# A change to a kernel

A Trainium2 kernel in Tile. Each change is traced through the code before it is run; then its result is given, and at the end why.

## The inputs

From the reference program:

~~~python
D_MODEL = 1024
BATCH = 1
SEQ = 1024
DEPTH = 2
PE_DIM = 256
EPS = 1e-6
NEG = -1e30
F32 = jnp.float32
CHUNK = 128
RET_HEADS = 4
RET_DK = 128
RET_DV = 256
ML_HEADS = 4
ML_DK = 128
ML_DV = 256
ML_CONV = 4
ML_F_BIAS_LO = 3.0
ML_F_BIAS_HI = 6.0
AB_SIZES = (RET_HEADS * RET_DK, RET_HEADS * RET_DK, RET_HEADS * RET_DV, RET_HEADS * RET_DV,
            ML_HEADS * ML_DK, ML_HEADS * ML_DK, ML_HEADS * ML_DV, ML_HEADS, ML_HEADS,
            ML_HEADS * ML_DV, ML_HEADS * ML_DV)
AB_IN = sum(AB_SIZES)
AB_MIX = RET_HEADS * RET_DV + ML_HEADS * ML_DV
NSA_HEADS = 16
NSA_GROUPS = 4
NSA_HPG = NSA_HEADS // NSA_GROUPS
NSA_DH = 64
CMP_STRIDE = 16
CMP_LEN = 2 * CMP_STRIDE
CMP_HIDDEN = 128
SEL_BLOCK = 64
SEL_TOPN = 4
WINDOW = 512
Q_BLOCK = 64
NSA_W = NSA_HEADS * NSA_DH
NSA_KV = NSA_GROUPS * NSA_DH
S5_GROUPS = 32
S5_GROUP_CH = 16
S5_STATE = 64
S5_WIDTH = S5_GROUPS * S5_GROUP_CH
CD_IN = sum(CD_SIZES)
CD_MIX = NSA_W + S5_WIDTH
~~~

The reference program's inputs, by name, type and shape:

~~~text
x: float32 [1, 1024, 1024]
p: float32 [2, 1, 1024, 256]
norm_pre: float32 [2, 1024]
norm_post: float32 [2, 1024]
pe_proj: float32 [2, 256, 1024]
pe_gate: float32 [2, 1024, 1024]
ab_w_in: float32 [1, 1024, 7176]
ret_norm: float32 [1, 1024]
ml_conv_w: float32 [1, 4, 1024]
ml_conv_b: float32 [1, 1024]
ml_gate_b: float32 [1, 8]
ml_norm: float32 [1, 1024]
ab_w_out: float32 [1, 2048, 1024]
cd_w_in: float32 [1, 1024, 4656]
cmp_pos_k: float32 [1, 32, 64]
cmp_pos_v: float32 [1, 32, 64]
cmp_w1_k: float32 [1, 2048, 128]
cmp_w2_k: float32 [1, 128, 64]
cmp_w1_v: float32 [1, 2048, 128]
cmp_w2_v: float32 [1, 128, 64]
s5_a_re: float32 [1, 32, 64]
s5_a_im: float32 [1, 32, 64]
s5_log_dt: float32 [1, 32]
s5_b_re: float32 [1, 32, 64, 16]
s5_b_im: float32 [1, 32, 64, 16]
s5_c_re: float32 [1, 32, 16, 64]
s5_c_im: float32 [1, 32, 16, 64]
s5_d: float32 [1, 512]
s5_w_glu: float32 [1, 512, 1024]
cd_w_out: float32 [1, 1536, 1024]
~~~

## The kernel

This version passes the check below. Parts that the changes do not touch are left out, as marked.

~~~python
from contextlib import ExitStack
import numpy as np
import concourse.bass as bass
import concourse.tile as tile
from concourse import mybir
import concourse._compat as _compat
def _quiet(msg, *args, **kwargs):
    pass
_compat.warn_once_per_call_stack = _quiet
_compat.log.warn_once_per_call_stack = _quiet
FT = mybir.dt.float32
FR = mybir.dt.float32r
AF = mybir.ActivationFunctionType
OP = mybir.AluOpType
AX = mybir.AxisListType
PSUM = bass.MemoryType.PSUM
DRAM = bass.MemoryType.DRAM
S = 1024
D = 1024
NT = 8
NEG = -1e30
EPS = 1e-6
def shape_constants():
# ... lines 24 to 27 left out
    sc = 128 ** -0.5
# ... lines 29 to 44 left out
    tt = 128 * np.arange(8)[None, :, None] + q[:, :, None]
# ... lines 46 to 71 left out
    lay, off = {}, 0
# ... lines 73 to 77 left out
def body(tc, A, out, dbg=None):
    nc = tc.nc
    v, s, g, t = nc.vector, nc.scalar, nc.gpsimd, nc.tensor
    ctx = ExitStack()
    def pool(name, bufs=1, **k):
        return ctx.enter_context(tc.tile_pool(name=name, bufs=bufs, **k))
    cst = pool("cst")
    dram = pool("dram", space=DRAM)
    wraw = pool("wraw", 3)
    wsp = pool("wsp", 6)
    sm = pool("sm", 4)
    px_ = ExitStack()
    psA = px_.enter_context(tc.tile_pool(name="psA", bufs=3, space=PSUM))
    psB = px_.enter_context(tc.tile_pool(name="psB", bufs=5, space=PSUM))
# ... lines 92 to 97 left out
    ident = C("ident")
# ... lines 99 to 102 left out
    def row_ap(ap, n, p=128):
        return bass.AP(tensor=ap.tensor, offset=ap.offset, ap=[[0, p], [1, n]])
    def mm(o, l, r, start, stop, **k):
        t.matmul(o, l, r, start=start, stop=stop, **k)
    def load_w(w, segs, kt0, nk=2, gain=None, wp=None):
        n = sum(b for _, b in segs)
        raw = wraw.tile([128, 2, 512], FT, name="raw", tag="raw")
# ... lines 110 to 114 left out
        wp = wp or wsp
        hi = wp.tile([128, 2, 512], FR, name="whi", tag="whi")
        lo = wp.tile([128, 2, 512], FR, name="wlo", tag="wlo")
# ... lines 118 to 126 left out
    def chunk(w, segs, nkt=8, kt0=0, gain=None):
        return [load_w(w, segs, kt0 + 2 * k, 2, gain) for k in range(nkt // 2)]
    def proj_tok(ps, uT, i, ck, n, c0=0, nkt=8, start=True, stop=True):
        uh, ul = uT
        for k in range(nkt):
            wh, wl = ck[k // 2]
            wh, wl = wh[:, k % 2, c0:c0 + n], wl[:, k % 2, c0:c0 + n]
            a, b = uh(k, i), ul(k, i)
            mm(ps, a, wh, start and k == 0, False)
            mm(ps, a, wl, False, False)
            mm(ps, b, wh, False, stop and k == nkt - 1)
    def proj_col(ps, uT, half, ck, c0, m=128, nkt=8):
# ... lines 139 to 146 left out
    def act_tiles(p, name):
        hi = [p.tile([128, 8, 512], FR, name=f"{name}h{i}") for i in range(2)]
        lo = [p.tile([128, 8, 512], FR, name=f"{name}l{i}") for i in range(2)]
# ... lines 150 to 156 left out
    def transpose_split(x, i, hi, lo, nk=8, off=None):
        for k4 in range(0, nk, 4):
            ps = psB.tile([128, 512], FT, name="trp", tag="psB")
            for k in range(4):
                t.transpose(ps[:, k * 128:(k + 1) * 128], x[:, (k4 + k) * 128:(k4 + k + 1) * 128], ident)
            ps3 = ps.rearrange("p (k n) -> p k n", k=4)
            if off is None:
                h_, l_ = hi[:, k4:k4 + 4, :], lo[:, k4:k4 + 4, :]
            else:
                h_, l_ = hi[:, k4:k4 + 4, off:off + 128], lo[:, k4:k4 + 4, off:off + 128]
            s.activation(h_, ps3, AF.Copy)
            v.tensor_tensor(l_, ps3, h_.bitcast(FT), op=OP.subtract)
    def rstd_of(ms, n, scale, name):
        a = sm.tile([128, n], FT, name=name + "a", tag=name + "a")
        v.tensor_scalar(a, ms, scale, EPS, op0=OP.mult, op1=OP.add)
# ... lines 172 to 174 left out
    mixR = dram.tile([S, 1024], FT, name="mixR")
    mixM = dram.tile([S, 1024], FT, name="mixM")
    yD = dram.tile([S, D], FT, name="yD")
# ... lines 178 to 183 left out
    akD = dram.tile([64, S], FT, name="akD")
    zD = dram.tile([S, S], FT, name="zD")
    mixN = dram.tile([S, S], FT, name="mixN")
    mixS = dram.tile([128, 8, 512], FT, name="mixS")
    rho = cst.tile([128, 32], FT, name="rho")
    hD = [dram.tile([S, D], FT, name=f"hD{i}") for i in range(3)]
# ... lines 190 to 197 stand in the diff
    for i in range(NT):
        xt = p2.tile([128, D], FT, name="xt", tag="q")
        nc.scalar.dma_start(xt, xin[i * 128:(i + 1) * 128, :])
        u = p2.tile([128, D], FT, name="u", tag="k")
        ms = sm.tile([128, 1], FT, name="ms", tag="ms")
        s.activation(u, xt, AF.Square, accum_out=ms)
        r = rstd_of(ms, 1, 1.0 / D, "rs")
        v.scalar_tensor_tensor(u, xt, r, g0, op0=OP.mult, op1=OP.mult)
        transpose_split(u, i, uhi[i // 4], ulo[i // 4], off=(i % 4) * 128)
    dx = p2.tile([128, 4, 256], FT, name="dx", tag="oo").rearrange("p a b -> p (a b)")
    nc.scalar.dma_start(dx, A["consts"][:, NC0:NC0 + 1024])
    gL = [float((1.0 - 2.0 ** (-5.0 - h)) ** 128) for h in range(4)]
    def gate_z(z_ps, dst):
        th = sm.tile([128, 256], FT, name="th", tag="th")
        s.activation(th, z_ps, AF.Tanh, scale=0.5)
        v.scalar_tensor_tensor(dst, th, 1.0, z_ps, op0=OP.add, op1=OP.mult)
    def head_out(y, z, mv, rr, dst, col, c4):
        for c in range(4):
            v.tensor_scalar(y[:, c, :], y[:, c, :], mv[:, c, 0:1], rr[:, c:c + 1], op0=OP.subtract, op1=OP.mult)
        v.tensor_tensor(y, y, z, op=OP.mult)
        nc.sync.dma_start(dst[c4 * 128:(c4 + 4) * 128, col:col + 256].rearrange("(c p) e -> p c e", p=128), y)
    def retention_head(h):
        cA = chunk(W0, [(h * 128, 128), (512 + h * 128, 128)])
        qx = p2.tile([128, S], FT, name="qx", tag="q")
        kT = p2.tile([128, S], FT, name="kT", tag="k")
        xi = dx[:, 512 + h * 128:512 + (h + 1) * 128]
        for m in range(2):
            for half in range(2):
                ps = psA.tile([128, 512], FT, name="pj", tag="psA")
                proj_col(ps, uT, half, cA, m * 128)
                hs = slice(half * 512, (half + 1) * 512)
# ... lines 229 to 244 left out
        for c4 in range(0, NT, 4):
            kz = p2.tile([128, 4, 128], FT, name="kz", tag="kz")
            ps = psB.tile([128, 512], FT, name="ktp", tag="psB")
            for c in range(4):
                t.transpose(ps[:, c * 128:(c + 1) * 128], kT[:, (c4 + c) * 128:(c4 + c + 1) * 128], ident)
            v.tensor_scalar(kz, ps.rearrange("p (c n) -> p c n", c=4),
                            C("zeta")[:, h:h + 1], None, op0=OP.mult)
            y = p2.tile([128, 1028], FT, name="y", tag="y")[:, :1024].rearrange("p (c e) -> p c e", c=4)
            st = sm.tile([128, 4, 6], FT, name="st", tag="st")
            mv = sm.tile([128, 4, 2], FT, name="mv", tag="mv")
            for cc in range(4):
                c = c4 + cc
                cs = slice(c * 128, (c + 1) * 128)
                sp = psB.tile([128, 512], FT, name="scp", tag="psB")
                mm(sp[:, :128], kT[:, cs], qx[:, cs], True, True)
                sc = p2.tile([128, 128], FT, name="sc", tag="sc", bufs=3)
                v.tensor_tensor(sc, sp[:, :128], dx[:, h * 128:(h + 1) * 128], op=OP.mult)
                vc = vv[c // 4][:, cc, :256]
                yp = psB.tile([128, 512], FT, name="yp", tag="psB")
                mm(yp[:, :256], sc, vc, True, state is None)
                if state is not None:
                    mm(yp[:, :256], qx[:, cs], state[:, :256], False, True)
                s.activation(y[:, cc, :], yp[:, :256], AF.Copy)
                v.bn_stats(st[:, cc, :], y[:, cc, :])
                v.bn_aggr(mv[:, cc, :], st[:, cc, :])
                if c < NT - 1:
                    kp = psB.tile([128, 512], FT, name="kvp", tag="psB")
                    mm(kp[:, :256], kz[:, cc, :], vc, True, True)
                    ns = p2.tile([128, 257], FT, name="state", tag="state")
                    if state is None:
                        s.activation(ns[:, :256], kp[:, :256], AF.Copy)
                    else:
                        v.scalar_tensor_tensor(ns[:, :256], state[:, :256], gL[h], kp[:, :256],
                                               op0=OP.mult, op1=OP.add)
# ... lines 279 to 289 stand in the diff
    def mlstm_gates(ga):
        f = ga[:, :, 4:8]
        gn = p2.tile([128, 8, 36], FT, name="gn", tag="gn", bufs=1)
        g.memset(gn, 0.0)
        ab = sm.tile([128, 8, 4], FT, name="ab", tag="ab", bufs=1)
# ... lines 295 to 297 left out
        v.scalar_tensor_tensor(gn[:, :, 32:36], f, 0.0, ab, op0=OP.min, op1=OP.subtract)
        v.tensor_copy(gn[:, :, 0:4], ga[:, :, 0:4])
        bc = p2.tile([128, S], FT, name="bc", tag="q")
        rt = p2.tile([128, S], FT, name="rt", tag="k")
        me = p2.tile([36, S], FT, name="me", tag="me", bufs=1)
        mr, er = me[0:4, :], me[32:36, :]
        one = p2.tile([36, 128], FT, name="one", tag="one", bufs=1)
        v.memset(one, 1.0)
        g.memset(rt, 0.0)
        for c4 in range(0, NT, 4):
            ps = psB.tile([128, 512], FT, name="gtp", tag="psB")
            for c in range(4):
                t.transpose(ps[:36, c * 128:(c + 1) * 128], gn[:, c4 + c, :], ident)
            for c in range(4):
                k = slice((c4 + c) * 128, (c4 + c + 1) * 128)
                v.tensor_tensor_scan(bc[0:4, k], one[32:36, :], ps[32:36, c * 128:(c + 1) * 128], 0.0,
                                     op0=OP.mult, op1=OP.add)
            k = slice(c4 * 128, c4 * 128 + 512)
            v.tensor_tensor(rt[0:4, k], ps[0:4, :], bc[0:4, k], op=OP.subtract)
        for c in range(NT):
            k = slice(c * 128, (c + 1) * 128)
# ... lines 319 to 356 left out
        ps = psB.tile([128, 512], FT, name="spp", tag="psB")
# ... lines 358 to 362 left out
    def mlstm_head(h):
# ... lines 364 to 366 left out
        for m in range(2):
# ... lines 368 to 375 left out
            v.tensor_scalar(acc, xp[:, 3:3 + S], cw[:, 3, j:j + 1], cb[:, j:j + 1], op0=OP.mult, op1=OP.add)
            for k in (2, 1, 0):
                v.scalar_tensor_tensor(acc, xp[:, k:k + S], cw[:, k, j:j + 1], acc, op0=OP.mult, op1=OP.add)
            s.activation(xp[:, :S], acc, AF.Tanh, scale=0.5)
# ... lines 380 to 386 left out
        for i in range(NT):
            if i % 4 == 0:
                z.append(p2.tile([128, 4, 256], FT, name="z", tag="z"))
            ps = psA.tile([128, 512], FT, name="pj", tag="psA")
            n = 264 if h == 0 else 256
            proj_tok(ps[:, :n], uT, i, cZ, n)
# ... lines 393 to 400 left out
        for i in range(NT):
            if i % 4 == 0:
                vv.append(p2.tile([128, 4, 257], FT, name="vv", tag="vv", bufs=3))
                g.memset(vv[-1][:, :, 256:257], 1.0)
                oo.append(p2.tile([128, 4, 256], FT, name="oo", tag="oo"))
            ps = psA.tile([128, 512], FT, name="pj", tag="psA")
# ... lines 407 to 412 stand in the diff
            sel = C("hsel")[:, h * 128:(h + 1) * 128]
            ps = psB.tile([128, 512], FT, name="mb", tag="psB")
            mm(ps, sel[0:4], me[0:4, hs], True, True)
            dm = p2.tile([128, 4, 128], FT, name="dm", tag="dm")
            v.scalar_tensor_tensor(dm, ps.rearrange("p (c n) -> p c n", c=4), -1.0,
# ... lines 418 to 420 left out
            ps = psB.tile([128, 512], FT, name="eb", tag="psB")
            mm(ps, sel[32:36], me[32:36, hs], True, True)
            qx = p2.tile([128, 512], FT, name="qx", tag="qx", bufs=1)
            v.scalar_tensor_tensor(qx, qT[:, hs], 0.5, ps, op0=OP.mult, op1=OP.mult)
            kz = p2.tile([128, 4, 128], FT, name="kz", tag="kz")
            ps = psB.tile([128, 512], FT, name="ktp", tag="psB")
            for c in range(4):
                t.transpose(ps[:, c * 128:(c + 1) * 128], kT[:, (c4 + c) * 128:(c4 + c + 1) * 128], ident)
            for c in range(4):
                v.tensor_scalar(kz[:, c, :], ps[:, c * 128:(c + 1) * 128], wn[:, c4 + c, h:h + 1], None, op0=OP.mult)
            y = p2.tile([128, 1028], FT, name="y", tag="y")[:, :1024].rearrange("p (c e) -> p c e", c=4)
# ... lines 432 to 434 left out
            for cc in range(4):
                c = c4 + cc
                cs = slice(c * 128, (c + 1) * 128)
                sp = psB.tile([128, 512], FT, name="scp", tag="psB")
                mm(sp[:, :128], kT[:, cs], qT[:, cs], True, True)
                sc = p2.tile([128, 128], FT, name="sc", tag="sc", bufs=3)
                v.scalar_tensor_tensor(sc, sp[:, :128], 0.25 * DKS, dm[:, cc, :], op0=OP.mult, op1=OP.mult)
                vc = vv[c // 4][:, cc, :]
                yp = psB.tile([128, 512], FT, name="yp", tag="psB")
                mm(yp[:, :257], sc, vc, True, state is None)
                if state is not None:
                    mm(yp[:, :257], qx[:, cc * 128:(cc + 1) * 128], state, False, True)
                v.scalar_tensor_tensor(y[:, cc, :], oo[c // 4][:, cc, :], 1.0, yp[:, :256], op0=OP.add, op1=OP.mult)
                s.activation(dn[:, cc:cc + 1], yp[:, 256:257], AF.Copy)
                v.bn_stats(st[:, cc, :], y[:, cc, :])
                v.bn_aggr(mv[:, cc, :], st[:, cc, :])
                if c < NT - 1:
                    kp = psB.tile([128, 512], FT, name="kvp", tag="psB")
                    mm(kp[:, :257], kz[:, cc, :], vc, True, True)
                    ns = p2.tile([128, 257], FT, name="state", tag="state")
                    if state is None:
                        s.activation(ns, kp[:, :257], AF.Copy)
# ... lines 457 to 462 stand in the diff
            v.tensor_scalar(dn, dn, 0.5, None, op0=OP.mult)
            va = sm.tile([128, 4], FT, name="va", tag="va")
            v.tensor_tensor(va, dn, dn, op=OP.mult)
            v.tensor_tensor(va, va, mv[:, :, 1], op=OP.mult)
            rr = rstd_of(va, 4, 1.0, "hn")
            v.tensor_tensor(rr, rr, dn, op=OP.mult)
# ... lines 469 to 509 stand in the diff
        s.activation(jk, y, AF.Square, accum_out=ms)
        r = rstd_of(ms, 1, 1.0 / D, "rs")
        x = pw.tile([128, D], FT, name="xr", tag="xr", bufs=2)
        nc.scalar.dma_start(x, resid[i * 128:(i + 1) * 128, :])
        v.scalar_tensor_tensor(y, y, r, gpost, op0=OP.mult, op1=OP.mult)
        v.tensor_tensor(y, y, x, op=OP.add)
        nc.sync.dma_start(dst[i * 128:(i + 1) * 128, :], y)
    def gate_stage(pw, layer, ext, src, dst, nxt=None):
# ... lines 518 to 557 stand in the diff
        C1 = 6.28125
# ... lines 559 to 581 stand in the diff
        s.activation(ml, ml, AF.Exp)
        for dst, turn, add in ((pi, 0.0, 0.0), (pr, 0.25, float(np.pi / 2))):
            v.tensor_scalar(q, tn, float(1.0 / PI2), turn, op0=OP.mult, op1=OP.add)
            v.tensor_scalar(q, q, 12582912.0, -12582912.0, op0=OP.add, op1=OP.add)
            v.scalar_tensor_tensor(dst, q, -C1, tn, op0=OP.mult, op1=OP.add)
            v.scalar_tensor_tensor(dst, q, -C2, dst, op0=OP.mult, op1=OP.add)
            if add:
                v.tensor_scalar(dst, dst, add, None, op0=OP.add)
            v.tensor_scalar(dst, dst, 3.1415925, -3.1415925, op0=OP.min, op1=OP.max)
            s.activation(dst, dst, AF.Sin)
        c8, s8 = tl("c8", 32), tl("s8", 32)
        v.tensor_copy(c8, pr[:, :, 8])
        v.tensor_scalar(s8[0:64], pi[0:64, :, 8], 1.0, None, op0=OP.mult)
        v.tensor_scalar(s8[64:128], pi[64:128, :, 8], 1.0, None, op0=OP.mult)
        v.tensor_copy(rho, ml[:, :, 8])
        tt(pr, pr, ml, OP.mult)
        tt(pi, pi, ml, OP.mult)
        vr, vi = p.tile([128, 32, 8], FT, name="vr"), p.tile([128, 32, 8], FT, name="vi")
# ... lines 600 to 605 stand in the diff
        tt(l2, l2, tq, OP.add)
        v.reciprocal(l2, l2)
        v.tensor_scalar(a1, pr[:, :, 1], -1.0, None, op0=OP.add)
        tt(cr, a1, ar, OP.mult)
        tt(tq, pi[:, :, 1], ai, OP.mult)
        tt(cr, cr, tq, OP.add)
        tt(cr, cr, l2, OP.mult)
        tt(ci, pi[:, :, 1], ar, OP.mult)
        tt(tq, a1, ai, OP.mult)
        tt(ci, ci, tq, OP.subtract)
        tt(ci, ci, l2, OP.mult)
        B, JB = p.tile([128, 32, 16], FT, name="B5"), p.tile([128, 32, 16], FT, name="JB")
        bre, bim = (A[n][0].rearrange("g p c -> p g c") for n in ("s5_b_re", "s5_b_im"))
        nc.gpsimd.dma_start(B[0:64], bre)
        nc.gpsimd.dma_start(B[64:128], bim)
        nc.gpsimd.dma_start(JB[0:64], bim)
# ... lines 622 to 628 stand in the diff
        tt(bb, bb, tb, OP.add)
# ... lines 630 to 635 stand in the diff
            for k, dst in enumerate((cc, jc)):
                cn = p.tile([128, 128], FT, name="cn", tag="cn")
                rows = slice(m * 128, (m + 1) * 128)
                nc.gpsimd.dma_start(cn[:, 0:64], (cre, cim)[k][rows, :])
                nc.gpsimd.dma_start(cn[:, 64:128], (cim, cre)[k][rows, :])
                ps = psB.tile([128, 512], FT, name="ctp", tag="psB")
                t.transpose(ps[:, :128], cn, ident)
                d = dst[:, m * 8:(m + 1) * 8, :]
# ... lines 644 to 734 stand in the diff
    vl = p3.tile([128, 8, S], FR, name="vl")
    def acc1(x):
        def f(k, i=None, half=None, l=None):
            if l is not None:
                return x[:, k, l::8]
            if half is not None:
                return x[:, k, half * 512:(half + 1) * 512]
            return x[:, k, i * 128:(i + 1) * 128]
        return f
# ... lines 744 to 754 stand in the diff
        px_.close()
        ctx.close()
        return
    W1 = A["cd_w_in"][0]
    def proj_perm(ps, uT, l, ck, n):
        uh, ul = uT
        for k in range(8):
# ... lines 762 to 764 left out
            mm(ps, a, wh, k == 0, False)
            mm(ps, a, wl, False, False)
            mm(ps, b, wh, False, k == 7)
    with ExitStack() as e:
        ps5 = e.enter_context(tc.tile_pool(name="ps5", bufs=1, reuse_waits="tile"))
        pb = e.enter_context(tc.tile_pool(name="pb", bufs=2, reuse_waits="tile"))
        Sn = ps5.tile([128, 32, 8, 16], FT, name="Sn")
        ck = chunk(W1, [(3632, 512)])
        for l in range(8):
            ps = psA.tile([128, 512], FT, name="pj", tag="psA")
            proj_perm(ps, uT, l, ck, 512)
            s.activation(Sn[:, :, l, :], ps.rearrange("p (g c) -> p g c", g=32), AF.Copy)
        ck = chunk(W1, [(4144, 512)])
        for l in range(8):
            ps = psA.tile([128, 512], FT, name="pj", tag="psA")
            proj_perm(ps, uT, l, ck, 512)
            z5 = pb.tile([128, 512], FT, name="z5", tag="z5")
            s.activation(z5, ps, AF.Tanh, scale=0.5)
# ... lines 783 to 833 left out
        for l in range(8):
            hi = pb.tile([128, 4, 128], FR, name="yhi", tag="yhi")
            lo = pb.tile([128, 4, 128], FR, name="ylo", tag="ylo")
# ... lines 837 to 843 left out
            th = pb.tile([128, 512], FT, name="th5", tag="th5")
# ... lines 845 to 857 left out
    def const_load(p, name, dst=None):
        o, n = LAY[name]
        x = dst if dst is not None else p.tile([128, n], FT, name="c_" + name)
        nc.scalar.dma_start(x, A["consts"][:, o:o + n])
        return x
    with ExitStack() as e:
        pc = e.enter_context(tc.tile_pool(name="pc", bufs=1, reuse_waits="tile"))
        pd = e.enter_context(tc.tile_pool(name="pd", bufs=2, reuse_waits="tile"))
# ... lines 866 to 870 left out
        for kv in range(2):
# ... lines 872 to 874 left out
            for m in range(2):
                for half in range(2):
# ... lines 877 to 879 left out
                    for b in range(2):
                        src = ps[b * 64:(b + 1) * 64, :]
# ... lines 882 to 925 left out
        for gg in range(4):
            for half in range(2):
                ps = psA.tile([128, 512], FT, name="pj", tag="psA")
                proj_col(ps, uT, half, ck, gg * 128)
                hi = pd.tile([128, 512], FR, name="ksh", tag="ksh")
                lo = pd.tile([128, 512], FR, name="ksl", tag="ksl")
# ... lines 932 to 957 left out
        for c in range(2):
            ck = chunk(W1, [(512 * c, 512)])
            for m in range(4):
                for half in range(2):
# ... lines 962 to 964 left out
                    for b in range(2):
                        src = ps[b * 64:(b + 1) * 64, :]
# ... lines 967 to 973 left out
    with ExitStack() as e:
        n1 = e.enter_context(tc.tile_pool(name="n1", bufs=1, reuse_waits="tile"))
        n2 = e.enter_context(tc.tile_pool(name="n2", bufs=2, reuse_waits="tile"))
        pS = e.enter_context(tc.tile_pool(name="pS", bufs=3, space=PSUM, reuse_waits="tile"))
        pT = e.enter_context(tc.tile_pool(name="pT", bufs=2, space=PSUM, reuse_waits="tile"))
        pV = e.enter_context(tc.tile_pool(name="pV", bufs=2, space=PSUM, reuse_waits="tile"))
        pC = e.enter_context(tc.tile_pool(name="pC", bufs=1, space=PSUM, reuse_waits="tile"))
# ... lines 981 to 990 left out
        def split(dst_shape, ps, tag, bufs):
            hi = n2.tile([128, 512], FR, name=tag + "h", tag=tag + "h", bufs=bufs)
            lo = n2.tile([128, 512], FR, name=tag + "l", tag=tag + "l", bufs=bufs)
# ... lines 994 to 996 left out
        def group(gg):
            K = []
            for b in range(2):
                kh = wsp.tile([128, 2, 512], FR, name="kh", tag="whi").rearrange("p a b -> p (a b)")
                kl = wsp.tile([128, 2, 512], FR, name="kl", tag="wlo").rearrange("p a b -> p (a b)")
                vt = wsp.tile([128, 2, 512], FR, name="vt", tag=("whi", "wlo")[b]).rearrange("p a (i d) -> p (a i) d", d=128)
                rows = slice(64 * b, 64 * b + 64)
# ... lines 1004 to 1010 left out
        def head(gg, i):
            rows = slice(i * 128, (i + 1) * 128)
# ... lines 1013 to 1024 left out
            sc = n2.tile([128, 4, 64], FT, name="scc", tag="scc")
# ... lines 1026 to 1057 left out
            ps = pC.tile([128, 512], FT, name="ct", tag="pc")
            for h in range(4):
                t.transpose(ps[:w, h * 128:(h + 1) * 128], sc[:, h, :w], ident)
            hi, lo = split(w, ps, "pth", 3)
            ps = pC.tile([128, 512], FT, name="co", tag="pc")
            for h in range(4):
                hs = slice(h * 128, (h + 1) * 128)
# ... lines 1065 to 1068 left out
        def scores(K, q2, q3, i, b, mask0, sums):
            nk = 128 * (i + 1) if b == 0 else 128 * min(i + 1, 5)
# ... lines 1071 to 1074 left out
            for h in range(4):
                pr = n2.tile([128, (S, 640)[b]], FT, name="pr", tag=f"pr{b}", bufs=(7, 7)[b])
                nm = n2.tile([128, 2], FT, name="nm", tag="nm", bufs=8)
                for c, (x, y) in enumerate(cuts):
                    ps = pS.tile([128, 512], FT, name="sc", tag="sc")
# ... lines 1080 to 1088 left out
        def values(K, P, k0, nk, o6, b):
            acc = pV.tile([128, 512], FT, name="av", tag="av")
            n = nk // 128
            for k in range(n):
                ps = pT.tile([128, 512], FT, name="pt", tag="pt")
                for h in range(4):
                    t.transpose(ps[:, h * 128:(h + 1) * 128], P[h][:, k * 128:(k + 1) * 128], ident)
                hi, lo = split(128, ps, "pth", 3)
# ... lines 1097 to 1108 left out
        for n, (gg, i) in enumerate(units):
            rows = slice(i * 128, (i + 1) * 128)
            cols = slice(256 * gg, 256 * gg + 256)
# ... lines 1112 to 1117 left out
            q2, q3, o6, mg = hs_.pop(n)
# ... lines 1119 to 1135 left out
            nc.sync.dma_start(mixN[rows, cols], zt)
    if dbg is not None and dbg["stop"] in ("nsa", "mix1"):
        nc.sync.dma_start(dbg["o"][:, :1024], mixN)
        if dbg["stop"] == "mix1":
            nc.sync.dma_start(dbg["o"][:, 1024:], mixS.rearrange("k l c -> (k l) c"))
        ctx.close()
        return
    qx_ = ExitStack()
    psA = qx_.enter_context(tc.tile_pool(name="psA2", bufs=3, space=PSUM, reuse_waits="tile"))
# ... lines 1145 to 1151 stand in the diff
        def sink_s(i, hf, ps):
            y = pq.tile([128, 512], FT, name="yr", tag="yr", bufs=3)
            s.activation(y, ps, AF.Copy)
            nc.sync.dma_start(yD[i * 128:(i + 1) * 128, hf * 512:(hf + 1) * 512], y)
        out_stage(pq, mixS.rearrange("k l c -> (k l) c"), W2, 8, ext, None, sink_s, nkt=4)
        ys1 = {}
        def sink_n(i, hf, ps):
            if hf == 0:
                ys1[i] = pq.tile([128, D], FT, name="y1", tag="y1", bufs=2)
                nc.scalar.dma_start(ys1[i], yD[i * 128:(i + 1) * 128, :])
            hs = slice(hf * 512, (hf + 1) * 512)
            v.tensor_tensor(ys1[i][:, hs], ys1[i][:, hs], ps, op=OP.add)
            if hf:
# ... lines 1165 to 1171 stand in the diff
    ctx.close()
_INS = {
    "x": (1, 1024, 1024), "p": (2, 1, 1024, 256), "norm_pre": (2, 1024), "norm_post": (2, 1024),
    "pe_proj": (2, 256, 1024), "pe_gate": (2, 1024, 1024), "ab_w_in": (1, 1024, 7176), "ret_norm": (1, 1024),
    "ml_conv_w": (1, 4, 1024), "ml_conv_b": (1, 1024), "ml_gate_b": (1, 8), "ml_norm": (1, 1024),
    "ab_w_out": (1, 2048, 1024), "cd_w_in": (1, 1024, 4656), "cmp_pos_k": (1, 32, 64), "cmp_pos_v": (1, 32, 64),
    "cmp_w1_k": (1, 2048, 128), "cmp_w2_k": (1, 128, 64), "cmp_w1_v": (1, 2048, 128), "cmp_w2_v": (1, 128, 64),
    "s5_a_re": (1, 32, 64), "s5_a_im": (1, 32, 64), "s5_log_dt": (1, 32), "s5_b_re": (1, 32, 64, 16),
# ... lines 1180 to 1182 left out
def kernel(**inputs):
# ... lines 1184 to 1187 left out
    arrays, A = {}, {}
    for name, shape in list(_INS.items()) + [("consts", CONST.shape)]:
# ... lines 1190 to 1192 left out
        A[name] = nc.dram_tensor(f"in_{name}_dram", a.shape, mybir.dt.from_np(a.dtype), kind="ExternalInput").ap()
    out = nc.dram_tensor("out_0_dram", (1, S, D), mybir.dt.float32, kind="ExternalOutput").ap()
    with _tile.TileContext(nc) as tc:
        body(tc, A, out[0])
    r = _run(nc, [arrays], core_ids=[0])
    return r.results[0]["out_0_dram"]
~~~

## The check

Each version is built for the chip and then run in the instruction-level simulator with its race detector on. The run must end, and the outputs must be finite and agree with the reference within bounds. A version can fail by a data race, a semaphore race, a deadlock, NaN or inf, wrong values, a read of memory that it has not written, or a refusal by the build. The simulator fills memory that was never written with NaN and refuses most reads of bytes that still belong to an earlier tile. Tile gives a tile its slot at its first write; tiles of one tag take their slots in the order in which the code first writes them, while other ready work may be reordered; a deadlock over slots is found when the kernel is built.

## Change 1, to the kernel above

~~~diff
--- before.py
+++ after.py
@@ -190,8 +190,9 @@
     W0 = A["ab_w_in"][0]
     xin = A["x"][0]
     ph1 = ExitStack()
-    p1 = ph1.enter_context(tc.tile_pool(name="p1", bufs=1, reuse_waits="tile"))
-    p2 = ph1.enter_context(tc.tile_pool(name="p2", bufs=2, reuse_waits="tile"))
+    ph2 = ExitStack()
+    p1 = ph1.enter_context(tc.tile_pool(name="p1", bufs=1, side="right", reuse_waits="tile"))
+    p2 = ph2.enter_context(tc.tile_pool(name="p2", bufs=2, reuse_waits="tile"))
     uT, uhi, ulo = act_tiles(p1, "u")
     g0 = p2.tile([128, 1028], FT, name="g0", tag="y")[:, :D]
     nc.sync.dma_start(g0, row_ap(A["norm_pre"][0], D))
@@ -279,11 +280,18 @@
                     state = ns
             rr = rstd_of(mv[:, :, 1], 4, 1.0, "hn")
             head_out(y, z[c4 // 4], mv, rr, mixR, h * 256, c4)
-    cw = cst.tile([128, 4, 8], FT, name="cw")
-    cb = cst.tile([128, 8], FT, name="cb")
-    for k in range(4):
-        nc.gpsimd.dma_start(cw[:, k, :], A["ml_conv_w"][0, k].rearrange("(j p) -> p j", p=128))
-    nc.gpsimd.dma_start(cb, A["ml_conv_b"][0].rearrange("(j p) -> p j", p=128))
+    cols = cst.tile([128, 56], FT, name="cols")
+    cw, cb, gn0 = cols[:, 0:32].rearrange("p (k j) -> p k j", k=4), cols[:, 32:40], cols[:, 40:56]
+    rows_ = p2.tile([64, 128], FT, name="rows", tag="sc", bufs=3)
+    for o, n, x in ((0, 32, A["ml_conv_w"][0].rearrange("k (j p) -> (k j) p", p=128)),
+                    (32, 8, A["ml_conv_b"][0].rearrange("(j p) -> j p", p=128)),
+                    (40, 8, A["ret_norm"][0].rearrange("(j p) -> j p", p=128)),
+                    (48, 8, A["ml_norm"][0].rearrange("(j p) -> j p", p=128))):
+        nc.scalar.dma_start(rows_[o:o + n, :], x)
+    ps = psB.tile([128, 512], FT, name="colp", tag="psB")
+    t.transpose(ps[:, :56], rows_[:56, :], ident[:56, :56])
+    v.tensor_copy(cols[:, 0:40], ps[:, 0:40])
+    v.tensor_scalar(gn0, ps[:, 40:56], 0.5, None, op0=OP.mult)
     gb = cst.tile([128, 8], FT, name="gb")
     nc.gpsimd.dma_start(gb, row_ap(A["ml_gate_b"][0], 8))
     DKS = 128 ** -0.5
@@ -407,6 +415,7 @@
             proj_tok(ps, uT, i, cB, 512)
             s.activation(vv[-1][:, i % 4, :256], ps[:, :256], AF.Copy)
             s.activation(oo[-1][:, i % 4, :], ps[:, 256:], AF.Tanh, scale=0.5)
+        yield
         state = None
         for c4 in range(0, NT, 4):
             hs = slice(c4 * 128, c4 * 128 + 512)
@@ -457,6 +466,7 @@
                     else:
                         v.scalar_tensor_tensor(ns, state, spb[:, h, c:c + 1], kp[:, :257], op0=OP.mult, op1=OP.add)
                     state = ns
+                yield
             v.scalar_tensor_tensor(dn, dn, -1.0, dn, op0=OP.mult, op1=OP.max)
             v.tensor_tensor(dn, dn, em[:, c4:c4 + 4, h], op=OP.max)
             v.reciprocal(dn, dn)
@@ -469,41 +479,54 @@
             head_out(y, z[c4 // 4], mv, rr, mixM, h * 256, c4)
     for h in range(4):
         retention_head(h)
-    for h in range(4):
-        mlstm_head(h)
-    if dbg is not None and dbg["stop"] == "mix":
-        nc.sync.dma_start(dbg["o"][:, :1024], mixR)
-        nc.sync.dma_start(dbg["o"][:, 1024:], mixM)
-        ph1.close()
-        px_.close()
-        ctx.close()
-        return
+    for h in range(3):
+        for _ in mlstm_head(h):
+            pass
+    last = mlstm_head(3)
+    next(last)
     ph1.close()
     class Ext:
-        def __init__(self, p, pattern):
-            self.p, self.pat, self.n = p, pattern, 0
+        def __init__(self, pools, pattern):
+            self.p, self.pat, self.n = dict(pools, w=wsp), pattern, 0
         def next(self):
             self.n += 1
-            return self.p if self.pat[(self.n - 1) % len(self.pat)] == "x" else wsp
+            return self.p[self.pat[(self.n - 1) % len(self.pat)]]
     def square_weights(w, ext, gain=None, kt0=0, nkt=8):
         return [[load_w(w, [(hf * 512, 512)], kt0 + 2 * k, 2, gain, ext.next()) for k in range(nkt // 2)]
                 for hf in range(2)]
     def local(hi, lo):
         return (lambda k, i=None: hi[:, k, :]), (lambda k, i=None: lo[:, k, :])
-    def out_stage(pw, src, w, kt0, ext, gain, sink, nkt=8, step=None):
+    def in_pairs(front, proj, after=None):
+        T = {0: front(0), 1: front(1)}
+        for i in range(0, NT, 2):
+            if i + 2 < NT:
+                T[i + 2] = front(i + 2)
+            proj(i, 0, T[i])
+            proj(i + 1, 0, T[i + 1])
+            proj(i, 1, T[i])
+            if i + 3 < NT:
+                T[i + 3] = front(i + 3)
+            if after is not None:
+                after(i)
+            proj(i + 1, 1, T[i + 1])
+            if after is not None:
+                after(i + 1)
+    def split_tile(pw, x, nk=8):
+        hi = pw.tile([128, 8, 128], FR, name="mhi", tag="thi", bufs=3)
+        lo = pw.tile([128, 8, 128], FR, name="mlo", tag="tlo", bufs=3)
+        transpose_split(x, 0, hi, lo, nk)
+        return hi, lo
+    def out_stage(pw, src, w, kt0, ext, gain, sink, nkt=8, after=None):
         wq = square_weights(w, ext, gain, kt0, nkt)
-        for i in range(NT):
+        def front(i):
             mt = pw.tile([128, 1024], FT, name="mt", tag="mt", bufs=2)
             nc.scalar.dma_start(mt[:, :nkt * 128], src[i * 128:(i + 1) * 128, :nkt * 128])
-            hi = pw.tile([128, 8, 128], FR, name="mhi", tag="thi", bufs=2)
-            lo = pw.tile([128, 8, 128], FR, name="mlo", tag="tlo", bufs=2)
-            transpose_split(mt, i, hi, lo, nkt)
-            for hf in range(2):
-                ps = psA.tile([128, 512], FT, name="op", tag="psA")
-                proj_tok(ps, local(hi, lo), i, wq[hf], 512, nkt=nkt)
-                sink(i, hf, ps)
-            if step is not None:
-                next(step, None)
+            return split_tile(pw, mt, nkt)
+        def proj(i, hf, T):
+            ps = psA.tile([128, 512], FT, name="op", tag="psA")
+            proj_tok(ps, local(*T), i, wq[hf], 512, nkt=nkt)
+            sink(i, hf, ps)
+        in_pairs(front, proj, after)
     def post_norm(pw, i, y, gpost, resid, dst):
         jk = pw.tile([128, D], FT, name="jk", tag="jk", bufs=1)
         ms = sm.tile([128, 1], FT, name="ms", tag="ms")
@@ -518,40 +541,49 @@
         wq = square_weights(A["pe_gate"][layer], ext)
         wp = pw.tile([128, 2, D], FT, name="wp", tag="wp", bufs=1)
         nc.sync.dma_start(wp, A["pe_proj"][layer].rearrange("(k p) c -> p k c", p=128))
-        for i in range(NT):
+        def front(i):
             rows = slice(i * 128, (i + 1) * 128)
-            h1 = pw.tile([128, D], FT, name="h1", tag="mt", bufs=2)
+            h1 = pw.tile([128, D], FT, name="h1", tag="h1", bufs=3)
             nc.scalar.dma_start(h1, src[rows, :])
-            pt = pw.tile([128, 256], FT, name="pt", tag="pt", bufs=1)
-            nc.scalar.dma_start(pt, A["p"][layer, 0, rows, :])
-            hi = pw.tile([128, 8, 128], FR, name="hhi", tag="thi", bufs=2)
-            lo = pw.tile([128, 8, 128], FR, name="hlo", tag="tlo", bufs=2)
-            transpose_split(h1, i, hi, lo)
-            ps = psB.tile([128, 512], FT, name="ptp", tag="psB")
+            return h1, split_tile(pw, h1)
+        def proj(i, hf, X):
+            h1, T = X
+            hs = slice(hf * 512, (hf + 1) * 512)
+            if hf == 0:
+                pt = pw.tile([128, 512], FT, name="pt", tag="th2", bufs=2)[:, :256]
+                nc.scalar.dma_start(pt, A["p"][layer, 0, i * 128:(i + 1) * 128, :])
+                ps = psB.tile([128, 512], FT, name="ptp", tag="psB")
+                for k in range(2):
+                    t.transpose(ps[:, k * 128:(k + 1) * 128], pt[:, k * 128:(k + 1) * 128], ident)
+                pTs[i] = pw.tile([128, 2, 128], FT, name="pT", tag="pT", bufs=2)
+                s.activation(pTs[i], ps[:, :256].rearrange("p (k n) -> p k n", k=2), AF.Copy)
+            pT = pTs[i]
+            pp = psB.tile([128, 512], FT, name="pp", tag="psB")
             for k in range(2):
-                t.transpose(ps[:, k * 128:(k + 1) * 128], pt[:, k * 128:(k + 1) * 128], ident)
-            pT = pw.tile([128, 2, 128], FT, name="pT", tag="pT", bufs=1)
-            s.activation(pT, ps[:, :256].rearrange("p (k n) -> p k n", k=2), AF.Copy)
-            for hf in range(2):
-                hs = slice(hf * 512, (hf + 1) * 512)
-                pp = psB.tile([128, 512], FT, name="pp", tag="psB")
-                for k in range(2):
-                    mm(pp, pT[:, k, :], wp[:, k, hs], k == 0, k == 1)
-                ps = psA.tile([128, 512], FT, name="gp", tag="psA")
-                proj_tok(ps, local(hi, lo), i, wq[hf], 512)
-                th = pw.tile([128, 512], FT, name="th2", tag="th2", bufs=2)
-                s.activation(th, ps, AF.Tanh, scale=0.5)
-                v.scalar_tensor_tensor(th, th, 1.0, pp, op0=OP.add, op1=OP.mult)
-                v.scalar_tensor_tensor(h1[:, hs], th, 0.5, h1[:, hs], op0=OP.mult, op1=OP.add)
-            nc.sync.dma_start(dst[rows, :], h1)
-            if nxt is not None:
-                uhi, ulo, gpre = nxt
-                u = pw.tile([128, D], FT, name="u1", tag="u1", bufs=1)
+                mm(pp, pT[:, k, :], wp[:, k, hs], k == 0, k == 1)
+            ps = psA.tile([128, 512], FT, name="gp", tag="psA")
+            proj_tok(ps, local(*T), i, wq[hf], 512)
+            th = pw.tile([128, 512], FT, name="th2", tag="th2", bufs=2)
+            s.activation(th, ps, AF.Tanh, scale=0.5)
+            v.scalar_tensor_tensor(th, th, 1.0, pp, op0=OP.add, op1=OP.mult)
+            v.scalar_tensor_tensor(h1[:, hs], th, 0.5, h1[:, hs], op0=OP.mult, op1=OP.add)
+            if hf:
+                nc.sync.dma_start(dst[i * 128:(i + 1) * 128, :], h1)
+                us[i] = h1
+        us, pTs = {}, {}
+        def turn(i):
+            if i > 0:
+                transpose_split(us.pop(i - 1), 0, nxt[0][(i - 1) // 4], nxt[1][(i - 1) // 4], off=((i - 1) % 4) * 128)
+            if i < NT:
+                h1 = us[i]
+                u = us[i] = pw.tile([128, D], FT, name="u1", tag="u1", bufs=1)
                 ms = sm.tile([128, 1], FT, name="ms", tag="ms")
                 s.activation(u, h1, AF.Square, accum_out=ms)
                 r = rstd_of(ms, 1, 1.0 / D, "rs")
-                v.scalar_tensor_tensor(u, h1, r, gpre, op0=OP.mult, op1=OP.mult)
-                transpose_split(u, i, uhi[i // 4], ulo[i // 4], off=(i % 4) * 128)
+                v.scalar_tensor_tensor(u, h1, r, nxt[2], op0=OP.mult, op1=OP.mult)
+        in_pairs(front, proj, None if nxt is None else turn)
+        if nxt is not None:
+            turn(NT)
     def s5_prepare(e):
         p = e.enter_context(tc.tile_pool(name="s5p", bufs=1, reuse_waits="tile"))
         PI2 = 2.0 * np.pi
@@ -559,23 +591,32 @@
         C2 = float(PI2 - C1)
         def tt(o, a, b, op):
             v.tensor_tensor(o, a, b, op=op)
+        def gt(o, a, b, op):
+            g.tensor_tensor(o, a, b, op=op)
         def tl(name, n, tag=None):
             return p.tile([128, n], FT, name=name, tag=tag or name)
         ar, ai, ld = tl("ar", 32), tl("ai", 32), tl("ld", 32)
-        for hf in range(2):
-            for src, dst in ((A["s5_a_re"][0], ar), (A["s5_a_im"][0], ai)):
-                nc.gpsimd.dma_start(dst[hf * 64:hf * 64 + 64, :], src.rearrange("g p -> p g"))
+        an = p.tile([32, 2, 2, 64], FT, name="an")
+        for k, src in enumerate((A["s5_a_re"][0], A["s5_a_im"][0])):
+            for hf in range(2):
+                nc.gpsimd.dma_start(an[:, k, hf, :], src)
         nc.gpsimd.dma_start(ld, row_ap(A["s5_log_dt"][0], 32))
+        yield
+        ps = psB.tile([128, 512], FT, name="anp", tag="psB")
+        for k in range(2):
+            t.transpose(ps[:, k * 32:(k + 1) * 32], an[:, k].rearrange("g a p -> g (a p)"), ident[:32, :32])
+        v.tensor_copy(ar, ps[:, 0:32])
+        v.tensor_copy(ai, ps[:, 32:64])
         s.activation(ld, ld, AF.Exp)
         x, th = tl("x5", 32), tl("th5", 32)
         tt(x, ar, ld, OP.mult)
         tt(th, ai, ld, OP.mult)
         shp = [128, 32, 9]
-        ml = p.tile(shp, FT, name="ml")
-        tn = p.tile(shp, FT, name="tn")
+        ml = p.tile(shp, FT, name="ml", tag="wt")
+        tn = p.tile(shp, FT, name="tn", tag="tmp5")
         pr = p.tile(shp, FT, name="pr")
         pi = p.tile(shp, FT, name="pi")
-        q = p.tile(shp, FT, name="q5")
+        q = p.tile(shp, FT, name="q5", tag="vt")
         for l in range(9):
             v.tensor_scalar(ml[:, :, l], x, float(l), None, op0=OP.mult)
             v.tensor_scalar(tn[:, :, l], th, float(l), None, op0=OP.mult)
@@ -600,6 +641,7 @@
         for l in range(8):
             v.tensor_copy(vr[:, :, l], pr[:, :, 7 - l])
             v.tensor_copy(vi[:, :, l], pi[:, :, 7 - l])
+        yield
         l2, a1, cr, ci, tq = tl("l2", 32), tl("a1", 32), tl("cr", 32), tl("ci", 32), tl("tq", 32)
         tt(l2, ar, ar, OP.mult)
         tt(tq, ai, ai, OP.mult)
@@ -622,7 +664,7 @@
         nc.gpsimd.dma_start(JB[64:128], bre)
         v.tensor_scalar(JB[0:64], JB[0:64], -1.0, None, op0=OP.mult)
         bb, jb = p.tile([128, 32, 16], FT, name="bb"), p.tile([128, 32, 16], FT, name="jb")
-        tb = p.tile([128, 32, 16], FT, name="tb")
+        tb = p.tile([128, 32, 16], FT, name="tb", tag="MC")
         crb, cib = (z[:, :, None].to_broadcast([128, 32, 16]) for z in (cr, ci))
         tt(bb, B, crb, OP.mult)
         tt(tb, JB, cib, OP.mult)
@@ -630,6 +672,7 @@
         tt(jb, JB, crb, OP.mult)
         tt(tb, B, cib, OP.mult)
         tt(jb, jb, tb, OP.subtract)
+        yield
         cc, jc = B, JB
         cre, cim = (A[n][0].rearrange("g c p -> (g c) p") for n in ("s5_c_re", "s5_c_im"))
         for m in range(4):
@@ -644,91 +687,108 @@
                 sv = ps[:, :128].rearrange("p (g c) -> p g c", g=8)
                 v.tensor_scalar(d[0:64], sv[0:64], -1.0 if k else 1.0, None, op0=OP.mult)
                 v.tensor_scalar(d[64:128], sv[64:128], -1.0, None, op0=OP.mult)
-        hs = p.tile([16, 4, 256], FT, name="hs")
+        hs = p.tile([16, 2, 256], FT, name="hs")
         v.memset(hs, 0.0)
         yield
-        for b in range(8):
-            gs = slice(b * 4, b * 4 + 4)
-            tmp = p.tile([128, 4, 9, 16], FT, name="tmp5", tag="tmp5")
+        for b in range(16):
+            gs = slice(b * 2, b * 2 + 2)
+            tmp = p.tile([128, 2, 9, 16], FT, name="tmp5", tag="tmp5")
             def power(o, n, l0, x1, p1, x2, p2, op):
-                sh = [128, 4, n, 16]
+                sh = [128, 2, n, 16]
                 a = lambda z: z[:, gs, None, :].to_broadcast(sh)
                 w = lambda z: z[:, gs, l0:l0 + n][:, :, :, None].to_broadcast(sh)
                 tt(o, a(x1), w(p1), OP.mult)
                 tt(tmp[:, :, :n, :], a(x2), w(p2), OP.mult)
                 tt(o, o, tmp[:, :, :n, :], op)
-            vt = p.tile([128, 4, 8, 16], FT, name="vt", tag="vt")
+            vt = p.tile([128, 2, 8, 16], FT, name="vt", tag="vt")
             power(vt, 8, 0, bb, vr, jb, vi, OP.add)
-            wt = p.tile([128, 4, 9, 16], FT, name="wt", tag="wt")
+            wt = p.tile([128, 2, 9, 16], FT, name="wt", tag="wt")
             power(wt, 9, 0, cc, pr, jc, pi, OP.add)
-            MO = p.tile([128, 4, 2, 128], FT, name="MO", tag="MO")
+            MO = p.tile([128, 2, 2, 128], FT, name="MO", tag="MO")
             v.tensor_copy(MO[:, :, 0, :].rearrange("p q (l c) -> p q l c", l=8), wt[:, :, 1:9, :])
-            o2 = p.tile([128, 4, 8, 16], FT, name="o2", tag="o2")
+            o2 = p.tile([128, 2, 8, 16], FT, name="o2", tag="o2")
             power(o2, 8, 1, jc, pr, cc, pi, OP.subtract)
             v.tensor_copy(MO[0:64, :, 1, :], o2[0:64].rearrange("p q l c -> p q (l c)"))
             v.tensor_scalar(MO[64:128, :, 1, :], o2[64:128].rearrange("p q l c -> p q (l c)"), -1.0, None, op0=OP.mult)
             nc.gpsimd.dma_start(s5D[:, gs, 192:448], MO.rearrange("p q a n -> p q (a n)"))
             yield
-            MC = p.tile([128, 4, 2, 128], FT, name="MC", tag="MC")
+            MC = p.tile([128, 2, 2, 128], FT, name="MC", tag="MC")
             ct, sn = MC[:, :, 0, :], MC[:, :, 1, :]
-            v.tensor_copy(ct[:, :, 0], c8[:, gs])
-            v.tensor_copy(sn[:, :, 0], s8[:, gs])
-            ta = p.tile([128, 4, 64], FT, name="ta", tag="ta")
+            g.tensor_copy(ct[:, :, 0], c8[:, gs])
+            g.tensor_copy(sn[:, :, 0], s8[:, gs])
+            ta = p.tile([128, 2, 64], FT, name="ta", tag="ta")
             n = 1
             while n < 128:
-                sh = [128, 4, n]
+                sh = [128, 2, n]
                 cn_, sn_ = ct[:, :, n - 1:n].to_broadcast(sh), sn[:, :, n - 1:n].to_broadcast(sh)
                 c_, s_, u_ = ct[:, :, 0:n], sn[:, :, 0:n], ta[:, :, 0:n]
-                tt(ct[:, :, n:2 * n], c_, cn_, OP.mult)
-                tt(u_, s_, sn_, OP.mult)
-                tt(ct[:, :, n:2 * n], ct[:, :, n:2 * n], u_, OP.subtract)
-                tt(sn[:, :, n:2 * n], s_, cn_, OP.mult)
-                tt(u_, c_, sn_, OP.mult)
-                tt(sn[:, :, n:2 * n], sn[:, :, n:2 * n], u_, OP.add)
+                gt(ct[:, :, n:2 * n], c_, cn_, OP.mult)
+                gt(u_, s_, sn_, OP.mult)
+                gt(ct[:, :, n:2 * n], ct[:, :, n:2 * n], u_, OP.subtract)
+                gt(sn[:, :, n:2 * n], s_, cn_, OP.mult)
+                gt(u_, c_, sn_, OP.mult)
+                gt(sn[:, :, n:2 * n], sn[:, :, n:2 * n], u_, OP.add)
                 n *= 2
-            v.tensor_scalar(sn[64:128], sn[64:128], -1.0, None, op0=OP.mult)
+            g.tensor_scalar(sn[64:128], sn[64:128], -1.0, None, op0=OP.mult)
             nc.gpsimd.dma_start(s5D[:, gs, 448:704], MC.rearrange("p q a n -> p q (a n)"))
-            MA = p.tile([128, 4, 192], FT, name="MA", tag="MA")
+            MA = p.tile([128, 2, 192], FT, name="MA", tag="MA")
             ps = psB.tile([128, 512], FT, name="vtp", tag="psB")
-            for k in range(4):
+            for k in range(2):
                 t.transpose(ps[:, k * 128:(k + 1) * 128], vt[:, k, :, :], ident)
-            p4 = ps.rearrange("p (q n) -> p q n", q=4)
+            p4 = ps[:, :256].rearrange("p (q n) -> p q n", q=2)
             s.activation(MA[:, :, 0:128], p4, AF.Copy)
             s.activation(MA[:, :, 128:192], p4[:, :, 0:64], AF.Copy)
             nc.gpsimd.dma_start(s5D[:, gs, 0:192], MA)
             ps = psB.tile([128, 512], FT, name="hp", tag="psB")
-            for k in range(4):
-                mm(ps[:16, k * 128:(k + 1) * 128], bb[:, b * 4 + k, :], wt[:, k, 0:8, :].rearrange("p l c -> p (l c)"), True, True)
-            s.activation(hs[:, :, 128:256], ps[:16, :].rearrange("p (q n) -> p q n", q=4), AF.Copy)
+            for k in range(2):
+                mm(ps[:16, k * 128:(k + 1) * 128], bb[:, b * 2 + k, :], wt[:, k, 0:8, :].rearrange("p l c -> p (l c)"), True, True)
+            s.activation(hs[:, :, 128:256], ps[:16, :256].rearrange("p (q n) -> p q n", q=2), AF.Copy)
             nc.gpsimd.dma_start(h5D[:, gs, :], hs)
             yield
     Wo = A["ab_w_out"][0]
-    with ExitStack() as e:
-        ext = Ext(e.enter_context(tc.tile_pool(name="wext", bufs=5, reuse_waits="tile")), "xw")
-        pq = e.enter_context(tc.tile_pool(name="pq", bufs=1, reuse_waits="tile"))
-        gn0 = pq.tile([128, 16], FT, name="gn0")
-        nc.gpsimd.dma_start(gn0[:, :8], A["ret_norm"][0].rearrange("(k p) -> p k", p=128))
-        nc.gpsimd.dma_start(gn0[:, 8:], A["ml_norm"][0].rearrange("(k p) -> p k", p=128))
-        v.tensor_scalar(gn0, gn0, 0.5, None, op0=OP.mult)
-        gpost = pq.tile([128, D], FT, name="gpost")
-        nc.sync.dma_start(gpost, row_ap(A["norm_post"][0], D))
-        def sink_r(i, hf, ps):
-            y = pq.tile([128, 512], FT, name="yr", tag="yr", bufs=3)
-            s.activation(y, ps, AF.Copy)
-            nc.sync.dma_start(yD[i * 128:(i + 1) * 128, hf * 512:(hf + 1) * 512], y)
-        prep = s5_prepare(e)
-        next(prep)
-        out_stage(pq, mixR, Wo, 0, ext, lambda k: gn0[:, k:k + 1], sink_r, step=prep)
-        ys = {}
-        def sink_m(i, hf, ps):
-            if hf == 0:
-                ys[i] = pq.tile([128, D], FT, name="y1", tag="y1", bufs=2)
-                nc.scalar.dma_start(ys[i], yD[i * 128:(i + 1) * 128, :])
-            hs = slice(hf * 512, (hf + 1) * 512)
-            v.tensor_tensor(ys[i][:, hs], ys[i][:, hs], ps, op=OP.add)
-            if hf:
-                post_norm(pq, i, ys[i], gpost, xin, hD[0])
-        out_stage(pq, mixM, Wo, 8, ext, lambda k: gn0[:, k:k + 1], sink_m, step=prep)
+    gain = lambda k: gn0[:, k:k + 1]
+    e1 = ExitStack()
+    pr_ = e1.enter_context(tc.tile_pool(name="pr", bufs=1, side="right", reuse_waits="tile"))
+    xr_ = e1.enter_context(tc.tile_pool(name="wextr", bufs=4, side="right", reuse_waits="tile"))
+    def sink_r(i, hf, ps):
+        y = pr_.tile([128, 512], FT, name="yr", tag="yr", bufs=1)
+        s.activation(y, ps, AF.Copy)
+        nc.sync.dma_start(yD[i * 128:(i + 1) * 128, hf * 512:(hf + 1) * 512], y)
+    def after_r(i):
+        for _ in range(2):
+            next(last, None)
+        if i == 3:
+            for _ in last:
+                pass
+            ph2.close()
+            state_["xl"] = ph4.enter_context(tc.tile_pool(name="wextl", bufs=2, reuse_waits="tile"))
+            state_["pq"] = e2.enter_context(tc.tile_pool(name="pq", bufs=1, reuse_waits="tile"))
+            state_["prep"] = s5_prepare(e2)
+        if i >= 3:
+            next(state_["prep"])
+            next(state_["prep"])
+    ph4, e2, state_ = ExitStack(), ExitStack(), {}
+    out_stage(pr_, mixR, Wo, 0, Ext(dict(r=xr_), "rrrrwwww"), gain, sink_r, after=after_r)
+    xl_, pq, prep = state_["xl"], state_["pq"], state_["prep"]
+    gpost = pq.tile([128, D], FT, name="gpost")
+    nc.sync.dma_start(gpost, row_ap(A["norm_post"][0], D))
+    ys = {}
+    def sink_m(i, hf, ps):
+        if hf == 0:
+            ys[i] = pq.tile([128, D], FT, name="y1", tag="y1", bufs=3)
+            nc.scalar.dma_start(ys[i], yD[i * 128:(i + 1) * 128, :])
+        hs = slice(hf * 512, (hf + 1) * 512)
+        v.tensor_tensor(ys[i][:, hs], ys[i][:, hs], ps, op=OP.add)
+        if hf:
+            post_norm(pq, i, ys[i], gpost, xin, hD[0])
+    def after_m(i):
+        for _ in range(4):
+            next(prep, None)
+    out_stage(pr_, mixM, Wo, 8, Ext(dict(r=xr_, l=xl_), "wwllrrrr"), gain, sink_m, after=after_m)
+    for _ in prep:
+        pass
+    e2.close()
+    e1.close()
     ph3 = ExitStack()
     p3 = ph3.enter_context(tc.tile_pool(name="p3", bufs=1, side="right", reuse_waits="tile"))
     vh = p3.tile([128, 8, S], FR, name="vh")
@@ -744,11 +804,12 @@
     uT = (acc1(vh), acc1(vl))
     halves = [[x[:, :, hf * 512:(hf + 1) * 512] for hf in range(2)] for x in (vh, vl)]
     with ExitStack() as e:
-        ext = Ext(e.enter_context(tc.tile_pool(name="wext2", bufs=3, reuse_waits="tile")), "xwxwxwww")
+        ext = Ext(dict(l=xl_), "wwwwwwll")
         pw = e.enter_context(tc.tile_pool(name="pw", bufs=1, reuse_waits="tile"))
         gpre = pw.tile([128, D], FT, name="gpre", tag="gpre")
         nc.sync.dma_start(gpre, row_ap(A["norm_pre"][1], D))
         gate_stage(pw, 0, ext, hD[0], hD[1], (halves[0], halves[1], gpre))
+    ph4.close()
     if dbg is not None and dbg["stop"] == "l0":
         nc.sync.dma_start(dbg["o"], hD[1])
         ph3.close()
@@ -1145,7 +1206,7 @@
     psB = qx_.enter_context(tc.tile_pool(name="psB2", bufs=5, space=PSUM, reuse_waits="tile"))
     W2 = A["cd_w_out"][0]
     with ExitStack() as e:
-        ext = Ext(e.enter_context(tc.tile_pool(name="wext3", bufs=6, reuse_waits="tile")), "xw")
+        ext = Ext(dict(x=e.enter_context(tc.tile_pool(name="wext3", bufs=6, reuse_waits="tile"))), "xw")
         pq = e.enter_context(tc.tile_pool(name="pq3", bufs=1, reuse_waits="tile"))
         gpost1 = pq.tile([128, D], FT, name="gpost")
         nc.sync.dma_start(gpost1, row_ap(A["norm_post"][1], D))
@@ -1165,7 +1226,7 @@
                 post_norm(pq, i, ys1[i], gpost1, hD[1], hD[2])
         out_stage(pq, mixN, W2, 0, ext, None, sink_n)
     with ExitStack() as e:
-        ext = Ext(e.enter_context(tc.tile_pool(name="wext4", bufs=6, reuse_waits="tile")), "xw")
+        ext = Ext(dict(x=e.enter_context(tc.tile_pool(name="wext4", bufs=6, reuse_waits="tile"))), "xw")
         pw = e.enter_context(tc.tile_pool(name="pw4", bufs=1, reuse_waits="tile"))
         gate_stage(pw, 1, ext, hD[2], out if out is not None else dbg["o"])
     qx_.close()
~~~

### Trace

**1. Hunks in order.**
- Pools: `p1` moves to the right side; `p2` moves to its own stack `ph2`.
- `cols` [128,56] replaces `cw`/`cb`, filled by a transpose of `rows_` (tag "sc") through one psB bank.
- `mlstm_head` gains yields: one after the projections, one per `cc`.
- Driver: head 3 is left half run in `last`; `ph1` closes; `Ext` takes a dict of pools; `in_pairs` and `split_tile` (thi/tlo, bufs=3) are new.
- `gate_stage`: front/proj/turn, tags "h1" (3), "th2" (2), "pT" (2), "u1" (1).
- `s5_prepare`: `an` transposed, tags shared (wt, tmp5, vt, MC), 16 blocks of 2, rotations on gpsimd.
- Output stages: `pr`, `wextr` on the right; `wextl`, `pq`, `s5p` on the left after `ph2.close()`.
- The layer-0 gate uses `wextl`; `wext3`/`wext4` go through the dict.

**2. Column constants.** Rows 0–31 of `rows_` are `(k j)`, so column k*8+j agrees with the `cw` view "p (k j)". Rows 32–39 are the bias, and 40–47 and 48–55 the two norms. The transpose reads `rows_[:56, :]` with `ident[:56, :56]` and writes [128,56]. All 56 rows are written by the four DMAs, and `gn0` carries the 0.5 as before. Every byte read has a writer.

**3. Does head 3 read `uT` after `ph1.close()`?** The first `yield` follows the `cB` loop, whose `proj_tok` is the last printed use of `uT`. Later code uses `kT`, `qT`, `vv`, `oo`, `z`, all outside `p1`. After that yield there are 8 more (2 × 4 `cc`). `after_r` spends two per i, so i=0..3 consumes 8, and `for _ in last: pass` runs the tail, including `head_out`, before `ph2.close()`. `mixM` is therefore fully written in code order before the second `out_stage` reads it.

**4. Weight slots.** The R stage takes 4 from `wextr` (4 slots) and 4 from `wsp` (6 slots). The M stage, "wwllrrrr", takes the 2 free `wsp` slots, 2 from `wextl`, then the 4 `wextr` slots, released by R's hf=0 projections, which are earlier in code. The gate, "wwwwwwll", reuses `wsp` and `wextl` after R and M. Every holder's readers precede the new writer, so the order of each tag can be met.

**5. `in_pairs` with thi/tlo of 3.** Fronts 0, 1, 2 fill three slots. front(3) comes after `proj(0, 1)`, the last reader of T[0]. front(4) comes after `proj(1, 1)`, and front(5) after `proj(2, 1)`. Each reused pair is dead in code order. In the M stage `y1` has 3 slots: y1 of 2 is made at `proj(2,0)`, y1 of 3 after `post_norm` of 0. No problem there.

**6. `s5_prepare`.** `an` [32,2,2,64] is read as [32,128] with `ident[:32, :32]`, giving [128,32]. The a-axis copies put the same 64 states on both halves. `ml` (tag wt, 288 floats) equals `wt` 2·9·16 = 288; `tn` likewise with `tmp5`; `tb` 512 equals `MC` 2·2·128. `ml`, `tn`, `q`, `tb` have their last reads before the block loop writes those tags. Yields number 4 + 32 = 36; `after_r` takes 10 and `after_m` up to 32, so the unguarded `next` calls in `after_r` cannot exhaust the generator. The gpsimd operations touch only SBUF, and the Trainium skill's PSUM page bars that engine only from PSUM; the `MA` copies from PSUM stay on ScalarE.

**7. `th2` and `pT`.** `proj(0,0)` takes th2 slots for pt and th, then `proj(1,0)` reuses pt's slot after its two transposes. pT of 2 replaces pT of 0, last read in `proj(0,1)`. These close.

**8. "h1" with 3 slots in the layer-0 gate.** Unlike `out_stage`, here front's source tile lives on: `us[i] = h1`, and `turn(i)` reads it by `s.activation(u, h1, AF.Square, accum_out=ms)` and the following `scalar_tensor_tensor`. `in_pairs` writes `T[i + 3] = front(i + 3)` before `after(i)`. Is the slot of h1_i free when h1_{i+3} is first written?
- i=0: h1_3 needs h1_0's slot, held until turn(0). turn(0) skips the transposes and writes the first `u1`; it needs nothing from front(3). It can be scheduled ahead, so this trip survives.
- front(4) needs h1_1: turn(1) is earlier in code, so it survives.

**9. i=2.** Code order: front(4), proj(2,0), proj(3,0), proj(2,1), front(5), turn(2).
- The h1 slots hold h1_2, h1_3, h1_4. h1_3 and h1_4 are first released later still, so h1_5's DMA needs the release of h1_2.
- h1_2's last readers are in turn(2), which write `u` (tag "u1", bufs=1). That slot holds u of 1.
- u of 1 is released only after `transpose_split(us.pop(i - 1), ...)` at the top of turn(2) has read it.
- Those transposes write `trp` tiles, tag "psB". In code, front(5)'s `trp` tiles of the same tag come first, and first writes within a tag keep code order.
- front(5)'s `trp` transposes read h1_5.

So h1_5 → release of h1_2 → turn(2)'s Square → release of u_1 → turn(2)'s psB tiles → front(5)'s psB tiles → h1_5.

**10. Can reordering break it?** Does a free PSUM bank help? Five psB slots do not matter, because the constraint is the order of first writes, not the count. Moving Square ahead of the transposes is barred by `bufs=1` on "u1". Had u1 two slots or h1 four, an edge would vanish; neither is in the code. `nxt` is given for layer 0, so `turn` is active; layer 1 passes None and has no such edge.

**11. Remaining places.** Pool closing is last-in first-out on each side: `pq`/`s5p`, then `pw`, then `wextl` on the left; `wextr`, `pr`, then `p3` on the right. The SBUF total cannot be formed, since `cst` and parts of `p2` are left out.

**12. Weighing.** The cycle in step 9 holds on every schedule and would be found while slots are assigned, before any simulation. No earlier certain fault was found. The forecast is a deadlock over slots in the layer-0 gate, at front(5) against turn(2).

Verdict before the run: it deadlocks (chance of passing: 7 in 100).

### Result

The version deadlocked.

~~~text
DeadlockException: Deadlock detected!
Tile whi_9810 (needed by I-9812, InstActivation from kernel.py::119) is waiting for a slot of tag 'whi' (without tag= or offset=, a tile's tag is its name) of pool 'wsp' (bufs=6); all of that tag's slots are held by whi_8855, whi_8861, whi_8867, whi_8873, whi_8879, whi_8885.
Tile raw_9826 (needed by I-9827, InstDMACopy from kernel.py::112) is waiting for a slot of tag 'raw' (without tag= or offset=, a tile's tag is its name) of pool 'wraw' (bufs=3); all of that tag's slots are held by raw_9808, raw_9814, raw_9820.
Tile h1_9278 (needed by I-9279, InstDMACopy from kernel.py::547) is waiting for a slot of tag 'h1' (without tag= or offset=, a tile's tag is its name) of pool 'pw' (bufs=3); all of that tag's slots are held by h1_8939, h1_9068, h1_9149.
Tile u1_9310 (needed by I-9312, InstActivation from kernel.py::581) is waiting for a slot of tag 'u1' (without tag= or offset=, a tile's tag is its name) of pool 'pw' (bufs=1); all of that tag's slots are held by u1_9141.
Tile th2_9426 (needed by I-9427, InstActivation from kernel.py::567) is waiting for a slot of tag 'th2' (without tag= or offset=, a tile's tag is its name) of pool 'pw' (bufs=2); all of that tag's slots are held by pt_9391, th2_9346.
If the tiles on a line above must be live at the same time, raise bufs= for their tag or give some of them another tag.
  line 1256, in kernel: with _tile.TileContext(nc) as tc:
~~~

## Trying a fix

Step 9 found this cycle: h1_9278 is front(5)'s tile, refused while h1_8939, h1_9068 and h1_9149 hold the three slots; u1_9310 is turn(2)'s, refused while u1_9141 holds the only one. `after(i)` must precede `front(i + 3)`; that order needs no further slot.

~~~diff
--- before.py
+++ after.py
@@ -505,8 +505,8 @@
             proj(i + 1, 0, T[i + 1])
             proj(i, 1, T[i])
+            if after is not None:
+                after(i)
             if i + 3 < NT:
                 T[i + 3] = front(i + 3)
-            if after is not None:
-                after(i)
             proj(i + 1, 1, T[i + 1])
             if after is not None:
~~~

turn(2) now writes its `trp` tiles and reads h1 of 2 before front(5) asks for either tag, so every awaited slot has its last reader earlier in code. No slot or byte is added. The output stages also run `after` before the odd front; the yields printed there hold no psB tile across them. What remains is a second fault hidden by the deadlock, such as a race or wrong values in the new preparation code, which seems the smaller likelihood. Chance of passing: 82 in 100.

The patched version passed the check.

The pass shows that putting `turn(2)` before `front(5)` breaks the cycle, and that no second fault stood behind the deadlock for the check. With three "h1" slots and one "u1" slot that order is enough; the "must" of the try is too strong, since a change that removes another edge of the cycle would break it too; the patched version was not run on a chip. The patch cures the fault. It gives up having `front(i + 3)` ahead of `after(i)`, in the output stages too, where nothing called for it. A fourth "h1" slot is another place to mend, its space not counted here.

## Why change 1 failed

The rule that decides the case is the stated one that tiles of one tag are first written in code order: it places `turn(2)`'s "psB" tiles behind those of `front(5)`. Of the cycle's links the message shows only the "h1" and "u1" waits, so the "psB" edge rests on that rule. The "whi", "raw" and "th2" waits it also lists belong to code behind the cycle. Before the change each row's `h1` and `u` were finished within its own trip of the loop, with no look-ahead across rows.

On a chip. The build stops while the instructions are being ordered, so no program exists and nothing reaches a chip.

The trace in hindsight. The forecast was right, and step 9 decided it: the message bears out its "h1" and "u1" waits. Step 8 correctly let i=0 through, since `turn(0)` transposes nothing. Step 3 rested on left-out lines of `mlstm_head` for the last use of `uT`, and step 11 left the SBUF total open. The patched version keeps all the other new lines, so its pass settles the doubts about weights, closing order and space as far as the check goes.

To carry over. When a loop is pipelined by hand, check for each tag with few slots whether a look-ahead write is placed before the code that frees its slot, and whether that freeing code needs a later tile of another shared tag, such as a PSUM tag, that the look-ahead also writes first.
